# A change to a kernel

A Trainium2 kernel in raw Bass. Each change is traced through the code before it is run; then its result is given, and at the end why.

## The inputs

From the reference program:

~~~python
D_MODEL = 1024
BATCH = 1
SEQ = 512
DEPTH = 1
D_MIX = D_MODEL
ATT_WIDTH = D_MIX // 2
POOL_WIDTH = D_MIX - ATT_WIDTH
HEAD_DIM = 64
N_HEADS = ATT_WIDTH // HEAD_DIM
IDX_HEADS = 4
IDX_DIM = 64
IDX_ROPE_DIM = 32
INDEX_TOPK = 256
POOL_WINDOWS = (2, 4, 8, 16)
N_POOL_GROUPS = len(POOL_WINDOWS)
POOL_CH = POOL_WIDTH // N_POOL_GROUPS
D_FF = 2816
ROPE_THETA = 10000.0
NORM_EPS = 1e-6
Q_BLOCK = 128
IN_SPLITS = (ATT_WIDTH, ATT_WIDTH, ATT_WIDTH, IDX_HEADS * IDX_DIM, IDX_DIM, IDX_HEADS, POOL_WIDTH)
IN_COLS = sum(IN_SPLITS)
GRID_W = 64
CTX_LEN = 256
A_HEADS = 8
A_KV_HEADS = 2
A_GROUPS = A_HEADS // A_KV_HEADS
B_HEADS = 8
B_KV_HEADS = 2
B_GROUPS = B_HEADS // B_KV_HEADS
WINDOW = 128
BLOCK = 128
CONV_WIDTH = 3
LN_EPS = 1e-5
QK_EPS = 1e-6
N_MOD = 6
DEEPNORM_ALPHA = (2.0 * DEPTH) ** 0.25
DEEPNORM_BETA = (8.0 * DEPTH) ** -0.25
OFF_QA = 0
OFF_KA = OFF_QA + A_HEADS * HEAD_DIM
OFF_VA = OFF_KA + A_KV_HEADS * HEAD_DIM
OFF_QB = OFF_VA + A_KV_HEADS * HEAD_DIM
def setup_inputs(seed=0):
    out = dict(first_inputs(seed))
    for name, value in second_inputs(seed + 1).items():
        if name != "x":
            out[name + "_2"] = value
    return out
def setup_inputs(seed=0):
    import zlib
    import numpy as np
    out = dict(_drawn_inputs(seed))
    spreads = {}
    factors = {'ffn1_norm': 4.541,
     'mix_norm': 3.858,
     'q_norm': 8.0,
     'k_norm': 8.0,
     'ffn2_norm': 7.579,
     'ctx_2': 8.0,
     'c_ctx_2': 4.854,
     'b_mod_2': 6.121,
     'b_in_2': 8.0,
     'attn_sink_2': 8.0,
     'q_norm_g_2': 8.0,
     'k_norm_g_2': 8.0,
     'w_branch_a_2': 2.715,
     'w_branch_b_2': 3.194,
     'ln1_b_2': 2.873,
     'conv_b_2': 8.0,
     'ln2_b_2': 2.851}
    for name, (base, spread) in spreads.items():
        noise = np.random.default_rng([zlib.crc32(name.encode()), seed]).standard_normal(out[name].shape)
        drawn = base * np.exp(spread * noise) if base else spread * noise
        out[name] = jnp.asarray(drawn.astype(out[name].dtype))
    for name, factor in factors.items():
        out[name] = (out[name] * factor).astype(out[name].dtype)
    return out
~~~

## The kernel

This version passes the check below. Parts that the changes do not touch are left out, as marked.

~~~python
from contextlib import ExitStack
import numpy as np
import concourse.bass as bass
from concourse import mybir
F32 = mybir.dt.float32
F32R = mybir.dt.float32r
I32 = mybir.dt.int32
ALU = mybir.AluOpType
ACT = mybir.ActivationFunctionType
AX_X = mybir.AxisListType.X
P = 128
D = 1024
S = 512
# ... lines 14 to 21 left out
NH = 8
ATT = NH * DH
NKV = 2
# ... lines 25 to 39 left out
SLOTS = 4
SLAB = 8 * P
CONST = {}
_at = 0
for _name, _w in (("ident", P), ("causal", P), ("band", 7 * P), ("inv_count", 16),
                  ("cos1", ST * DH), ("sin1", ST * DH), ("cosi", ST * IDX_ROT), ("sini", ST * IDX_ROT),
                  ("cos2", ST * DH), ("sin2", ST * DH)):
    CONST[_name] = (_at, _w)
    _at += _w
N_CONST = _at
# ... lines 50 to 53 left out
def constants():
    out = np.zeros((P, N_CONST), np.float32)
    row, col = np.arange(P)[:, None], np.arange(P)[None, :]
    def put(name, value):
        a, w = CONST[name]
# ... lines 59 to 61 left out
    put("causal", np.where(col > row, neg, np.float32(0)))
    before = np.where(col >= row, np.float32(0), neg)
    after = np.where(col <= row, np.float32(0), neg)
# ... lines 65 to 82 left out
class Chain:
# ... lines 84 to 89 left out
    def loop(self, first, end, per, body):
        if first >= end:
            return
        start, links = self.n, self.links
        if end - first == 1:
            body(first)
        else:
            with self.engine.Fori(first, end) as i:
                self.n = start + (i - first) * per
                body(i)
        assert self.links - links == per, (self.links - links, per)
        self.n = start + (end - first) * per
def loop(engine, first, end, body):
    if end - first == 1:
        body(first)
    elif end > first:
        with engine.Fori(first, end) as i:
            body(i)
# ... lines 108 to 111 left out
def _build(nc, t, stack):
    stages = []
    def stage(name, slabs, width, sources):
        base = sum(s["slabs"] for s in stages)
        dmas = len(sources(0, 0))
        raw = sum(s["slabs"] // SLOTS * s["dmas"] for s in stages)
        stages.append(dict(name=name, slabs=slabs, width=width, sources=sources, base=base,
                           dmas=dmas, raw=raw, its=slabs // SLOTS))
    def kview(w):
        return w.rearrange("(k p) n -> p k n", p=P)
    def ffn(name, gate, up, up_off, down):
        for n, (f0, nf) in enumerate(PARTS_OF[name]):
            stage(f"{name}_up{n}", 2 * nf, SLAB, lambda i, j, f0=f0: [
# ... lines 125 to 128 left out
    def columns(name, w, first, n):
        stage(name, n, SLAB, lambda i, j: [(0, kview(w)[:, :, bass.ds((i * 4 + j) * P + first, P)])])
# ... lines 131 to 135 left out
    stage("ctxkv", 4, SLAB, lambda i, j: [(0, kview(w_in2)[:, 4 * (j % 2):4 * (j % 2) + 4,
# ... lines 137 to 151 left out
    stage("merge", KT, SLAB, lambda i, j: [
# ... lines 153 to 164 left out
    def sb(name, cols, dt=F32):
        return stack.enter_context(nc.sbuf_tensor(name, [P, cols], dt))
    first_byte = {}
    def region(name, cols):
        first_byte[name] = (nc.sbuf_base, cols * 4)
        return stack.enter_context(nc.sbuf_tensor(name + "_room", [P, cols], F32))
    def at(name, where, cols, dt=F32):
        room, first = where
        base, size = first_byte[room]
        assert (first + cols) * 4 <= size, (name, room)
        return nc.alloc_sbuf_tensor_at(name, [P, cols], dt, offset=base + first * 4)
    x = sb("x", KT * S)
    region("act", 2 * KT * S)
    region("hid", 2 * KT * S)
    region("free", 8320)
    region("kv", 4608)
    region("stats", 3 * S)
    actH = at("actH", ("act", 0), KT * S, F32R)
# ... lines 183 to 189 stand in the diff
    wL = at("wL", ("low", 0), SLOTS * SLAB, F32R)
    region("const", N_CONST)
    const = at("const", ("const", 0), N_CONST)
    cols = sb("cols", 4 * P)
    ones = sb("ones", P)
    gain0 = sb("gain0", KT)
    zero = sb("zero", 1)
    rB = at("rB", ("stats", 0), S)
    acc = at("acc", ("stats", S), S)
    sq = at("sq", ("stats", 2 * S), S)
    rn = sb("rn", ST)
    small = sb("small", 4 * 64)
    modc = sb("modc", 48)
    modx = sb("modx", 16)
    silu_c = sb("silu_c", 16)
    gain1 = sb("gain1", 2 * DH)
    gain2 = sb("gain2", 2 * DH)
    region("rope", 4 * ST * DH + 512)
    ropeT = at("ropeT", ("rope", 0), 4 * ST * DH)
    biasx = at("biasx", ("rope", 4 * ST * DH), 512)
    sink = sb("sink", 2 * NH)
    kHA = at("kHA", ("kv", 0), NKV * (CTX + S), F32R)
    kHB = at("kHB", ("kv", 1536), NKV * (CTX + S), F32R)
    kLA = at("kLA", ("free", 8320 - NKV * (CTX + S)), NKV * (CTX + S), F32R)
# ... lines 214 to 216 left out
    pool_head = sb("pool_head", 16)
    inv_w = sb("inv_w", len(POOL_WINDOWS))
    k_scale = sb("k_scale", ST * NH)
    ssq = sb("ssq", 64)
    stat = sb("stat", 4 * 32)
    ln_col = sb("ln_col", 2 * KT)
    ln_mean = sb("ln_mean", 4 * ST)
    ln_out = sb("ln_out", 2 * KT)
    exp_of_zero = sb("exp_of_zero", 1)
    def cv(name):
        a, w = CONST[name]
        return const[:, a:a + w]
    ident = cv("ident")
    def col(name, n):
        g, first, _ = VEC[name]
        return cols[:, bass.ds(n + (g * P + first), 1)]
    g1 = at("g1", ("free", 0), S)
    sg = at("sg", ("free", S), S)
    ur = at("ur", ("free", 2 * S), S)
    h = at("h", ("free", 3 * S), S)
    xnat = at("xnat", ("hid", 0), ST * D)
    vec_rows = at("vec_rows", ("hid", ST * D), 4 * P)
    mod_raw = at("mod_raw", ("free", 4 * S), 4096)
    mod_acc = at("mod_acc", ("free", 4 * S + 4096), 1024)
    hcH = [at("hcH0", ("kv", 4 * S), 4 * CTX, F32R), at("hcH1", ("free", 12 * S + 9 * P), 4 * CTX, F32R)]
    hcL = [at("hcL0", ("hid", 6 * S), 4 * CTX, F32R), at("hcL1", ("hid", 14 * S), 4 * CTX, F32R)]
    ctx_nat = at("ctx_nat", ("kv", 0), CT * D)
    tA = at("tA", ("free", 0), S)
    tB = at("tB", ("free", S), S)
    u_pool = at("u_pool", ("free", 2 * S), 4 * S)
    work = at("work", ("free", 6 * S), 9 * P)
    v1 = at("v1", ("free", 6 * S + 9 * P), ST * ATT)
    pool_w = at("pool_w", ("free", 10 * S + 9 * P), 4 * P)
    kctx = at("kctx", ("kv", 0), 4 * P)
    rel = at("rel", ("free", 12 * S + 9 * P), 2 * S)
    qiT = at("qiT", ("hid", 0), 4 * S)
    kiT = at("kiT", ("hid", 4 * S), S)
    rel_room = [at(f"rel_i{n}", ("hid", n * S), S) for n in (5, 6, 7, 11, 12, 13, 14, 15)]
    pi = at("pi", ("hid", KT * S), ST * IDX_COLS)
    q1 = at("q1", ("hid", 0), ST * ATT)
    k1 = at("k1", ("hid", KT * S), ST * ATT)
    qT1 = at("qT1", ("kv", 4 * P), 2 * NH * P)
    kT1 = at("kT1", ("act", 0), 4 * S)
    attn1 = at("attn1", ("free", 2 * S), ST * ATT)
    prob1 = [at(f"prob1_{n}", ("act", 8 * S + n * 768), 768) for n in range(3)]
    probT1 = at("probT1", ("act", 8 * S + 3 * 768), 2 * 768)
    prob2A = [at("prob2A0", ("low", 2 * SLAB), 640), at("prob2A1", ("free", ST * 1536), 640),
# ... lines 264 to 272 stand in the diff
    gates = at("gates", ("hid", 0), 16 * S)
    qA = at("qA", ("act", 0), NH * S, F32R)
    qB = at("qB", ("act", NH * S), NH * S, F32R)
    qA0 = at("qA0", ("const", CONST["cos1"][0]), NH * P, F32R)
    inv_rows = sb("inv_rows", 2 * P)
    attnT = at("attnT", ("free", 0), 8 * S)
    attnL = at("attnL", ("free", 0), 8 * S, F32R)
    mA = at("mA", ("free", 2 * ST * ATT), S)
    mB = at("mB", ("free", 2 * ST * ATT + S), S)
    cg = at("cg", ("free", 0), 2 * S)
    cu = at("cu", ("free", 2 * S), 2 * S)
    h3 = at("h3", ("free", 6 * S), S)
    sq2 = at("sq2", ("free", 4 * S), 2 * S)
    dev = at("dev", ("free", 10 * S), 2 * S)
    early = at("early", ("free", 7 * S), S)
    ln2_gB = at("ln2_gB", ("kv", 0), D)
    ln2_bB = at("ln2_bB", ("kv", D), D)
    out_nat = at("out_nat", ("free", 8 * S), ST * D)
    aff = at("aff", ("free", 8 * S), 2 * HS)
# ... lines 292 to 301 left out
    raw_in = [sem(f"raw_in{j}") for j in range(SLOTS)]
# ... lines 303 to 334 left out
    att_qk, q2_rot, q2_T, q2_hi, q2_lo, k2_hi = (sem(n) for n in ("att_qk", "q2_rot", "q2_T", "q2_hi", "q2_lo", "k2_hi"))
    logit, probs, prob_T, probT_a, probT_v, pv, attn_out = (sem(n) for n in (
        "logit", "probs", "prob_T", "probT_a", "probT_v", "pv", "attn_out"))
    quad_pv, inverted, attn_high, attn_low = sem("quad_pv"), sem("inverted"), sem("attn_high"), sem("attn_low")
# ... lines 339 to 352 left out
    def units1():
        for tile in range(ST):
            for head in range(NH):
                w = P * (tile + 1)
                yield dict(W=w,
                           products=[(0, [(qT1[:, ((tile % 2) * NH + head) * P:][:, 0:P],
                                           kT1[:, (head // 2) * S:(head // 2) * S + w])])], col0=0,
                           mask=cv("causal") if tile == 0 else work[:, P * (tile * (tile + 1) // 2 - 1):][:, 0:w],
# ... lines 361 to 363 left out
    def units2(q, kH, kL, v, banded):
        for tile in range(ST):
            for head in QUAD_HEADS:
# ... lines 367 to 369 left out
                if not banded:
                    blocks, pieces = list(range(CT + ST)), [(context, 512), (context + 512, 256)]
# ... lines 372 to 380 left out
                own = (qA0[:, head * P:(head + 1) * P] if banded and tile == 0 else
                       q[:, head * S + tile * P:][:, 0:P])
                for key, w in pieces:
                    products.append((at_col, [(own, kH[:, key:key + w]), (own, kL[:, key:key + w])]))
                    at_col += w
                yield dict(W=P * len(blocks), products=products, col0=first, mask=mask,
                           v=[v[:, b * NKV * DH + kv * DH:][:, 0:DH] for b in blocks], head=head, sink=banded)
    group1 = list(units1())
    group2 = list(units2(qA, kHA, kLA, vA, True)) + list(units2(qB, kHB, kLB, vB, False))
# ... lines 390 to 408 stand in the diff
    MOD_FIRST = {("f1", 2): 4, ("f2", 0): 7, ("f2", 1): 11}
    CTX_SUMS = {("f1_down0", 1, 0): 0, ("f1_up1", 0, 0): 1, ("f1_up1", 2, 0): 2, ("f1_down1", 0, 1): 3}
    ACT_BEFORE = {"f1": 0, "f2": 2 * KT, "f3": 5 * KT}
    SILU_BEFORE = {f"f{a}_up{n}": NF * (a - 1) + f0 for a in (1, 2) for n, (f0, _) in enumerate(PARTS)}
    SQUARED = [(k, 0, S) for k in range(4)] + [(k, half * HS, HS) for half in range(2) for k in range(4, KT)]
    MISC_DMAS = 7
    DVE_LOWS = 0
    PROVISIONAL = 4.0 / 3.0
    X_BANK = (4, 5, 6, 7, 2, 3, 1, 4)
    blocks_of = [u["W"] // P for u in group1 + group2]
# ... lines 419 to 426 left out
    GROUPS1, QUADS2 = len(group1) // NH, len(group2) // 4
    vec_sources = [("ffn1_norm", t["ffn1_norm"][0]), ("mix_norm", t["mix_norm"][0]), ("ffn2_norm", t["ffn2_norm"][0]),
                   ("b_mod", t["b_mod_2"][0]), ("b_gate", t["b_in_2"][0, 1536:]), ("ln1_g", t["ln1_g_2"][0]),
                   ("ln1_b", t["ln1_b_2"][0]), ("ln2_g", t["ln2_g_2"][0]), ("ln2_b", t["ln2_b_2"][0]),
                   ("c", t["c_2"][0]), ("c_ctx", t["c_ctx_2"]), ("pool_scale", t["pool_scale"][0]),
                   ("conv_b", t["conv_b_2"][0]), ("conv_w0", t["conv_w_2"][0, 0]), ("conv_w1", t["conv_w_2"][0, 1]),
                   ("conv_w2", t["conv_w_2"][0, 2])]
    VEC_DMAS = len(vec_sources) - 1
    def prob_of(n):
        if n < len(group1):
            return prob1[n % 3]
# ... lines 438 to 444 stand in the diff
    def quad_of(buf, quad):
        tiles = buf[:, quad // 8 * 4 * S:][:, 0:4 * S].rearrange("p (k s) -> p k s", s=S)
        return tiles[:, quad % 2 * 2:quad % 2 * 2 + 2, quad % 8 // 2 * P:][:, :, 0:P]
    def attended(buf, what, n):
        return tile(buf, n) if what == "tile" else quad_of(buf, n)
    def tile(buf, n, w=S):
        return buf[:, bass.ds(n * w, w)]
    def bank(b, w=512, first=0):
        return ps[:, b, first:first + w]
    def turned(n, branch):
        what, h, q = TURNS2[n]
        own, other = (lower, upper) if branch == 0 else (upper, lower)
        src = ps[own, TURN_BANK[n], :].rearrange("p (m s) -> p m s", m=2 if what == "c" else 4)
        if what == "q":
            into = (qA, qB)[branch][:].rearrange("p (m s) -> p m s", m=NH)[:, 4 * h:4 * h + 4, q * P:(q + 1) * P]
            if branch == 0 and q == 0:
                into = qA0[:].rearrange("p (m s) -> p m s", m=NH)[:, 4 * h:4 * h + 4, :]
            return src, into[own], into[other], None
        high, low = ((b[:].rearrange("p (v s) -> p v s", v=NKV)) for b in ((kHA, kHB)[branch], (kLA, kLB)[branch]))
        if what == "c":
            return src, high[own, :, 0:CTX], low[own, :, 0:CTX], high[other, :, 0:CTX]
        src = ps[own, TURN_BANK[n], :]
        return src, high[own, h, CTX:], low[own, h, CTX:], high[other, h, CTX:]
# ... lines 468 to 504 left out
    @block.sync
    def _(sp):
        def first_half_slab(half, done):
            src = stages[0]["sources"](0, 0)[0][1][:, 4 * half:4 * half + 4, :]
            sp.dma_start(raw[:, half * 512:half * 512 + 512].rearrange("p (k n) -> p k n", k=4), src).then_inc(done, 16)
        for half in range(2):
            for q in range(ST):
                sp.dma_start(xnat[:, q * D + half * 512:][:, 0:512],
                             t["x"][0, q * P:(q + 1) * P, half * 512:(half + 1) * 512]).then_inc(x_in[half * ST + q], 16)
            first_half_slab(half, (first_in, raw_in[0])[half])
# ... lines 515 to 520 stand in the diff
                    "p (k n) -> p k n", k=k)
                sp.dma_start(dst, src).then_inc(raw_in[j], 16)
        def slabs(st, first, end):
# ... lines 524 to 530 stand in the diff
                for j in range(1, SLOTS):
                    slab(st, 0, j, first=True)
                begun = 1
                sp.wait_ge(cleared, 1)
                for name, src in vec_sources[1:]:
                    g, first, n = VEC[name]
                    sp.dma_start(vec_rows[first:first + n, g * P:(g + 1) * P],
                                 src.rearrange("(r c) -> r c", c=P)).then_inc(vec_in, 16)
            if st["name"] == "q":
                sp.wait_ge(mod_cols, 7)
                sp.wait_ge(slab_done, stage_of["idx"]["base"])
                sp.dma_start(pool_w[:].rearrange("c (g d) -> c g d", g=4),
                             t["pool_w"][0].rearrange("g c d -> c g d")).then_inc(misc_in, 16)
            if st["name"] == "f2_up2":
                sp.wait_ge(mod_cols, 12)
                sp.dma_start(bias2[:], t["b_in_2"][0:1, 0:1536].broadcast_to([P, 1536])).then_inc(bias_in, 16)
            if st["name"] == "f3_up1":
                sp.wait_ge(slab_done, stage_of["f3_up0"]["base"])
                sp.dma_start(ln2_gB[:], t["ln2_g_2"].broadcast_to([P, D])).then_inc(gb_in, 16)
                sp.dma_start(ln2_bB[:], t["ln2_b_2"].broadcast_to([P, D])).then_inc(gb_in, 16)
            slabs(st, begun, st["its"])
        for n in range(2 * ST):
            q, half = n // 2, n % 2
            sp.wait_ge(fin_v, n + 1)
            sp.dma_start(t["out"][0, q * P:(q + 1) * P, half * 512:(half + 1) * 512],
                         out_nat[:, q * D + half * 512:q * D + half * 512 + 512]).then_inc(stored, 16)
        sp.wait_ge(stored, 16 * 2 * ST)
    @block.gpsimd
    def _(pool):
# ... lines 560 to 564 left out
        def lows(st, i, then=None, slots=range(SLOTS), halves=(0, 1)):
            for j in slots:
                a, w = j * SLAB, st["width"]
                for n, b in [(n, a + n * (w // 2)) for n in halves]:
                    pool.wait_ge(hi_ready, i * 8 + ((st["base"] + j) * 2 + n + 1))
                    nc.gpsimd.tensor_tensor(wL[:, b:b + w // 2], raw[:, b:b + w // 2], wH[:, b:b + w // 2].bitcast(F32),
# ... lines 571 to 613 left out
        for st in stages:
# ... lines 615 to 633 left out
            else:
                if st["name"] == "merge":
                    pool.wait_ge(q2_rot, 1)
                    pool.wait_ge(lo_ready, (st["base"]) * 2)
                    for low, half in ((kLA, upper), (kLB, lower)):
                        G.memset(low[half, :].bitcast(F32), 0.0).then_inc(low_zero, 1)
# ... lines 640 to 649 left out
                if st["name"] == "merge":
                    lows(st, 0, slots=(0, 1))
                    for n, piece in enumerate(HIGHS):
                        if piece == ("quad", 10):
                            lows(st, 0, slots=(2, 3))
                        pool.wait_ge(attn_high, n + 1)
                        G.tensor_tensor(attended(attnL, *piece), attended(attnT, *piece),
                                        attended(actH, *piece).bitcast(F32), ALU.subtract).then_inc(attn_low, 1)
# ... lines 658 to 673 left out
                loop(pool, begun, st["its"], lambda i, st=st: lows(st, i))
    @block.tensor
    def _(pe):
# ... lines 677 to 692 left out
        def feature_tiles(name, opH, opL, ready, K=KT, drained=drained_v, after=None, late=None, peel=0, during=None, tail=None,
                          first=None, paired=False):
            st = stage_of[name]
            def body(i, js=range(SLOTS)):
                for j in js:
                    pe.wait_ge(drained, i * 4 + (drain_base[name] + j - 3))
                    for k in range(K):
                        if k in (0, K // 2):
                            pe.wait_ge(lo_ready, i * 8 + ((st["base"] + j) * 2 + (1 if k == 0 else 2)))
                        if j == 0:
                            pe.wait_ge(ready[0], ready[1] + k + 1)
                        a = j * SLAB + k * P
                        mm = split_product(bank(j), wH[:, a:a + P], wL[:, a:a + P],
                                           opH[:, k * S:(k + 1) * S], opL[:, k * S:(k + 1) * S], k == 0, k == K - 1)
                        if during and (i, j, k) == (1, 0, 3):
                            during()
                        if tail and isinstance(i, int) and k < K - 1:
                            tail(j, k)
                    mm.then_inc(slab_done, 1)
                    if after and isinstance(i, int):
                        after(i, j)
                    if tail and isinstance(i, int):
                        tail(j, K - 1)
                    if late and j == 1 and not (isinstance(i, int) and i == 0):
                        late(i - 1)
            for i in range(peel):
                if i == 0 and first:
                    first()
                elif i == 0 and paired:
                    slab_pair(name, ready, K, after=after)
                    body(0, range(2, SLOTS))
                else:
                    body(i)
            loop(pe, peel, st["its"] - (1 if tail else 0), body)
            if tail:
                body(st["its"] - 1)
        def slab_pair(name, ready, K, after=None):
            st, d0 = stage_of[name], drain_base[name]
            for ks in (range(K - 1), (K - 1,)):
                for j in range(2):
                    for k in ks:
# ... lines 734 to 738 left out
                        a = j * SLAB + k * P
# ... lines 740 to 745 left out
        def token_tiles(name, width, bank0, before, after=None, tiles=None, inside=None, bank_free=None):
            st = stage_of[name]
            before()
            for j in range(SLOTS):
                for kk in range(2):
                    k, a = 2 * j + kk, j * SLAB + kk * width
# ... lines 752 to 798 left out
        def first_slabs():
# ... lines 800 to 817 left out
            for j in range(1, SLOTS):
                pe.wait_ge(lo_ready, (j + 1) * 2)
                for k in range(KT):
                    a = j * SLAB + k * P
# ... lines 822 to 836 left out
        def token_halves(name, ready, K, seen, early, hook):
            st, d0 = stage_of[name], drain_base[name]
            slab_pair(name, ready, K)
            for j in range(2, SLOTS):
                pe.wait_ge(lo_ready, (st["base"] + j + 1) * 2)
                pe.wait_ge(drained_v, d0 + j - 3)
                for k in range(K):
                    a = j * SLAB + k * P
# ... lines 845 to 848 left out
            for half in range(2):
                for j in range(SLOTS):
# ... lines 851 to 855 left out
                    for k in range(K):
                        a = j * SLAB + k * P
# ... lines 858 to 885 left out
        def third_slabs():
            st, d0 = stage_of["f3_up0"], drain_base["f3_up0"]
            for half in range(2):
                for js in ((0, 1, 2), (3,)):
                    for k in range(KT):
                        for j in js:
# ... lines 892 to 898 left out
                            a = j * SLAB + k * P
# ... lines 900 to 912 left out
        def up_down(name, hid0, first_hook, during=None):
            for n, (f0, nf) in enumerate(PARTS_OF[name]):
# ... lines 915 to 919 left out
                feature_tiles(f"{name}_up{n}", actH, actL, ready, after=hooked,
                              peel={("f2", 1): 2, ("f1", 1): 4}.get((name, n), 1 if n == 0 or sums else 0), late=sums,
                              first={("f1", 0): first_slabs, ("f3", 0): third_slabs}.get((name, n)))
# ... lines 923 to 939 left out
        def mod_sums(i, ctx_too):
            pe.wait_ge(mod_half, (i + 1) * 2)
            if not isinstance(i, int) or i > 0:
# ... lines 943 to 956 left out
        def mod_hook(name, n):
            def sums(i):
                if (name, n) == ("f1", 2) and isinstance(i, int) and i == 0:
                    pe.wait_ge(ctx_drained, KT)
                if (name, n) == ("f2", 1) and not (isinstance(i, int) and i == 0):
# ... lines 962 to 965 left out
        st = stage_of["ctxkv"]
        for j in range(SLOTS):
            pe.wait_ge(lo_ready, (st["base"] + j + 1) * 2)
            for kk in range(4):
                k, a = 4 * (j % 2) + kk, j * SLAB + kk * 256
# ... lines 971 to 988 left out
        def idx_turns():
            pe.wait_ge(idx_rot, ST)
            for q in range(ST):
                a = q * IDX_COLS
                for pair in range(2):
                    nc.tensor.transpose(bank(4 + pair, P, q * P), pi[:, a + pair * P:a + (pair + 1) * P], ident)
# ... lines 995 to 1007 left out
        st = stage_of["pool"]
        for j in range(SLOTS):
            pe.wait_ge(lo_ready, (st["base"] + j + 1) * 2)
            pe.wait_ge(drained_v, drain_base["ctxkv"] + j + 1)
            for k in range(KT):
                a = j * SLAB + k * P
# ... lines 1014 to 1039 left out
        def tile_turn(q):
            if q:
                pe.wait_ge(qk_out, 3 * q)
            for src, b in ((q1, 1), (k1, 3)):
# ... lines 1044 to 1049 left out
                for pair in range(4):
                    mm = nc.tensor.transpose(bank(b, P, pair * P), src[:, q * ATT + pair * P:][:, 0:P], ident)
# ... lines 1052 to 1100 left out
        def first_attention():
            def values(n):
                u = group1[n]
                g, head = n // NH, n % NH
                pe.wait_ge(probT_a, n + 1)
                if n == 0:
                    pe.wait_ge(drained_a, drain_base["v"] + 4)
                if V_TURNS[n + 1] > 0:
                    pe.wait_ge(probT_v, V_TURNS[n + 1])
                if head == 0 and g >= 2:
                    pe.wait_ge(attn_out, g - 1)
                for b, v in enumerate(u["v"]):
                    mm = product(bank(6 + g % 2, DH, head * DH), probT1[:, (n % 2) * 768 + b * P:][:, 0:P], v,
                                 b == 0, b == len(u["v"]) - 1)
                mm.then_inc(pv, 1)
            for n in range(len(group1)):
# ... lines 1117 to 1119 left out
                if n > 0:
                    values(n - 1)
                during1(n)
            values(len(group1) - 1)
        def logits2(u):
# ... lines 1125 to 1130 left out
            for c, pairs in group2[u]["products"]:
# ... lines 1132 to 1134 left out
        def quad_values(quad, pieces=range(2)):
            blocks = len(group2[4 * quad]["v"])
            for piece in pieces:
                quad_piece(quad, piece * (blocks // 2), (blocks // 2, blocks)[piece])
        def quad_piece(quad, first, end):
            n, pairs = len(group1) + 4 * quad + 3, (2 * quad, 2 * quad + 1)
            values = [group2[2 * i]["v"] for i in pairs]
# ... lines 1142 to 1147 left out
            for b in range(first, end):
                for half, v, i in zip((lower, upper), values, pairs):
                    product(ps[half, 6, 0:256], v[b], probT_of(i)[:, b * 256:(b + 1) * 256], b == 0, b == len(v) - 1)
            if end < len(values[0]):
                return
            pe.wait_ge(inverted, quad + 1)
            a = 96 + (quad * 4) % 32
            for m in range(2):
                for n, half in enumerate((lower, upper)):
                    mm = product(ps[half, 6, 256 + m * P:][:, 0:P], stat[:, a + 2 * n + m:][:, 0:1].broadcast_to([P, DH]),
                                 ident, True, True)
            mm.then_inc(quad_pv, 1)
        def second_attention():
            for u in range(len(group2)):
# ... lines 1162 to 1169 stand in the diff
        first_attention()
        def out1_part(j, ks):
            for k in ks:
                if j == 0 and k < 4:
                    pe.wait_ge(hid_ready, NF + 4 + k + 1)
                a = j * SLAB + k * P
                mm = split_product(bank(j), wH[:, a:a + P], wL[:, a:a + P],
                                   hidH[:, k * S:(k + 1) * S], hidL[:, k * S:(k + 1) * S], k == 4, k == 3)
            return mm
# ... lines 1179 to 1218 left out
        def first_turns(j, k):
            if (j, k) == (0, KT - 1):
                pe.wait_ge(drained_v, drain_base["merge"])
# ... lines 1222 to 1237 left out
        def merge_part(j, ks):
            for k in ks:
                if j == 0:
                    pe.wait_ge(attn_low, len(HIGHS) if k >= 6 else len(HIGHS) - 1 if k >= 4 else highs_to("tile", 3))
                a = j * SLAB + k * P
# ... lines 1243 to 1245 left out
        merge_base = stage_of["merge"]["base"]
        pe.wait_ge(logit, len(group1) + len(group2))
        pe.wait_ge(lo_ready, (merge_base + 4) * 2)
        merge_part(0, range(4))
        quad_values(QUADS2 - 1)
        merge_part(1, range(4))
        for j in range(SLOTS):
            merge_part(j, range(4, KT)).then_inc(slab_done, 1)
            if j + 2 < SLOTS:
                merge_part(j + 2, range(4))
        for j in range(SLOTS):
            pe.wait_ge(lo_ready, (merge_base + 4 + j + 1) * 2)
            pe.wait_ge(drained_v, drain_base["merge"] + j + 1)
            for k in range(KT):
                a = j * SLAB + k * P
# ... lines 1261 to 1290 left out
    def _(act):
        chain = Chain(act, a_step)
        link = chain.link
        act.dma_start(ident, t["const"][:, 0:P]).then_inc(const_in, 16)
        act.wait_ge(cleared, 1)
        act.dma_start(vec_rows[0:KT, 0:P], vec_sources[0][1].rearrange("(r c) -> r c", c=P)).then_inc(gain_in, 16)
        def load_mod(chunk, halves=range(2)):
            for half in halves:
                if not isinstance(chunk, int) or chunk > 0:
# ... lines 1300 to 1303 left out
        def split(st, i, j):
            if st is None:
                return
            a, w = j * SLAB, st["width"]
            act.wait_ge(raw_in[j], i * (16 * st["dmas"]) + 16 * (st["raw"] + st["dmas"]))
            if st["name"] != "f1_up0" or not isinstance(i, int):
                act.wait_ge(slab_done, i * 4 + (st["base"] + j - 3))
            for b in (a, a + w // 2):
                nc.scalar.activation(wH[:, b:b + w // 2], raw[:, b:b + w // 2], ACT.Copy).then_inc(hi_ready, 1)
        def slabs(name, per, drain, finish=None, unroll=False, last=None):
            st = stage_of[name]
            def body(i, then, k):
                for j in range(SLOTS):
                    drain(i, j)
                    split(then, k, j)
                if finish:
                    finish(i)
            if unroll:
                for i in range(st["its"] - 1):
                    body(i, st, i + 1)
            else:
                chain.loop(0, st["its"] - 1, per, lambda i: body(i, st, i + 1))
# ... lines 1326 to 1328 left out
            else:
                body(st["its"] - 1, nxt.get(name), 0)
# ... lines 1331 to 1334 left out
        def half_of_first_slab(half, landed):
            act.wait_ge(landed, 16)
            nc.scalar.activation(wH[:, half * 512:half * 512 + 512], raw[:, half * 512:half * 512 + 512],
# ... lines 1338 to 1353 left out
        act.dma_start(const[:, P:], t["const"][:, P:]).then_inc(tables_in, 16)
# ... lines 1355 to 1388 left out
        for n in range(len(PARTS)):
            def next_chunk(i, n=n):
                if n == 1 and i in (1, 3):
                    load_mod(3 + i // 2)
                if n == 2 and not isinstance(i, int):
# ... lines 1394 to 1402 left out
        def token_stage(name, bank0, into, width, wait=None, first=None, order=range(ST)):
            st = stage_of[name]
            for j in range(SLOTS - 1):
# ... lines 1406 to 1408 left out
            if name != "v":
                act.wait_ge(slab_done, st["base"] + SLOTS)
# ... lines 1411 to 1418 left out
            if not first:
                split(nxt[name], 0, SLOTS - 1)
# ... lines 1421 to 1430 left out
        def relus(first, end):
            for n in range(first, end):
# ... lines 1433 to 1437 left out
        for j in range(SLOTS):
# ... lines 1439 to 1465 left out
        def during1(n):
# ... lines 1467 to 1470 left out
            if n == 9:
                split(stage_of["out1"], 0, SLOTS - 1)
        def exps(n):
            act.wait_ge(logit, n + 1)
            c = n % 32
            p = prob_of(n)[:, 0:(group1 + group2)[n]["W"]]
# ... lines 1477 to 1517 left out
        def turned_high(n, branch):
            act.wait_ge(q2_T, n + 1)
            src, high, _, copy = turned(n, branch)
            nc.scalar.activation(high, src, ACT.Copy).then_inc(q2_hi, 1)
            if copy is not None:
                nc.scalar.activation(copy, src, ACT.Copy).then_inc(k2_hi, 1)
        def last_gates(i):
            gate(i, 0)
            for piece in EARLY_PARTS[0]:
                turned_high(*piece)
            split(stage_of["merge"], 0, 0)
            gate(i, 1)
            for piece in EARLY_PARTS[1]:
                turned_high(*piece)
            split(stage_of["merge"], 0, 1)
            gate(i, 2)
            nc.scalar.activation(exp_of_zero[:], zero[:], ACT.Exp).then_inc(exp_begun, 1)
        def attended_high(what, n):
            act.wait_ge(attn_out, GROUPS1 + (QUADS2 // 2 if what == "tile" else n + 1))
            act.wait_ge(att_qk, len(group1) + len(group2) // 2)
            nc.scalar.activation(attended(actH, what, n), attended(attnT, what, n), ACT.Copy).then_inc(attn_high, 1)
        def second_attention():
            def copy(u):
# ... lines 1541 to 1548 stand in the diff
                a = 64 + (quad * 4) % 32
                act.wait_ge(sink_sum, quad + 1)
                nc.scalar.activation(stat[:, a:a + 4], stat[:, a:a + 4], ACT.Exp).then_inc(sink_exp, 1)
            exps(len(group1))
# ... lines 1553 to 1564 stand in the diff
                    attended_high(*HIGHS_AT[u])
                if u in SPLIT_AT:
                    split(stage_of["merge"], 0, SPLIT_AT[u])
        nc.scalar.activation(exp_of_zero[:], zero[:], ACT.Sigmoid).then_inc(table_ready, 1)
        slabs("gates", 0, gate, last=last_gates)
        second_attention()
        attended_high("quad", QUADS2 - 1)
        act.wait_ge(drained_a, drain_base["gates"] + 16)
        nc.scalar.activation(tile(gates, 15), tile(gates, 15), ACT.Sigmoid).then_inc(late_gate, 1)
        nc.scalar.activation(exp_of_zero[:], zero[:], ACT.Sqrt).then_inc(table_ready, 1)
        slabs("merge", 0, nothing)
# ... lines 1576 to 1642 left out
        def squared(n, first=0):
# ... lines 1644 to 1652 left out
        def deviation(pair):
            act.wait_ge(fin_var, pair + 1)
            nc.scalar.activation(small[:, 16 + 2 * pair:18 + 2 * pair], small[:, 2 * pair:2 * pair + 2],
# ... lines 1656 to 1679 left out
    def _(dve):
# ... lines 1681 to 1778 left out
        def add_down(name):
            st, d0 = stage_of[name], drain_base[name]
            def body(i, hook=None):
                for j in range(SLOTS):
                    m = i * 4 + j
                    if hook:
                        hook(i, j)
                    dve.wait_ge(slab_done, i * 4 + (st["base"] + j + 1))
                    V.scalar_tensor_tensor(tile(x, m), bank(j), 0.5, tile(x, m), ALU.mult, ALU.add).then_inc(drained_v, 1)
            if name == "f1_down0":
                for i in range(2):
                    body(i, first_chunks)
            else:
                chain.loop(0, 2, 0, body)
# ... lines 1793 to 1802 left out
        def last_down(name, scale, gain, act0, hi0, sq0, acc0):
            st, d0 = stage_of[name], drain_base[name]
            link(V.memset(acc[:], 0.0))
            def body(i):
                for j in range(SLOTS):
                    m = i * 4 + j
                    dve.wait_ge(slab_done, i * 4 + (st["base"] + j + 1))
                    V.scalar_tensor_tensor(tile(x, m), bank(j), scale, tile(x, m), ALU.mult, ALU.add).then_inc(drained_v, 1)
                    dve.wait_ge(drained_v, i * 4 + (d0 + j + 1))
                    dve.wait_ge(act_hi, i * 4 + (hi0 + j + 1))
                    V.scalar_tensor_tensor(tile(actL, m), tile(x, m), col(gain, m), tile(actH, m).bitcast(F32),
                                           ALU.mult, ALU.subtract).then_inc(act_ready, 1)
                    dve.wait_ge(sq_ready, i * 4 + (sq0 + j + 1))
                    add_term(sq[:], i * 4 + (acc0 + j + 1))
            chain.loop(0, 2, 0, body)
# ... lines 1818 to 1828 left out
        def modded(name, n, i, hid0):
            chunk = i + MOD_FIRST[name, n]
            hidden(f"{name}_up{n}", i, 0, hid0)
            if not (isinstance(i, int) and i == 0):
# ... lines 1833 to 1844 left out
        def modded_part(name, n, nf, hid0):
            modded(name, n, 0, hid0)
            chain.loop(1, nf // 2, 2 * 3 + 1, lambda i: modded(name, n, i, hid0))
            mod_columns(nf // 2 - 1 + MOD_FIRST[name, n], False)
        for n, (f0, nf) in enumerate(PARTS):
# ... lines 1850 to 1856 left out
            else:
                chain.loop(0, nf // 2, 0, lambda i, f0=f0: [hidden("f1_up0", i, q, f0) for q in range(2)])
# ... lines 1859 to 1917 left out
        for n in range((ST - 1) * IDX_HEADS):
# ... lines 1919 to 1927 left out
            if head == IDX_HEADS - 1:
                link(V.tensor_tensor(m[:, q * P:], m[:, q * P:], cv("causal"), ALU.add))
        def pick(q, first=0, end=TOPK // 8):
            m, top = mask_of(q), small[:, 0:8]
            for _ in range(first, end):
                link(V.max(top, m))
                link(V.match_replace(m, top, m, TAKEN))
            if end == TOPK // 8:
# ... lines 1936 to 1963 left out
        def rest_of_v(n):
            if n == 1:
                pick(3, 5, 6)
                for q, (done, count) in ((1, (v_block, 2)), (3, (slab_done, stage_of["v"]["base"] + SLOTS))):
                    dve.wait_ge(done, count)
                    V.tensor_scalar(tile(v1, q), bank(4 + q), rn[:, q:q + 1], None, ALU.mult).then_inc(v_late, 1)
        def masked(n, src):
            u, c = (group1 + group2)[n], n % 32
# ... lines 1972 to 2005 left out
                    logits(n + 2)
                if n % NH == 1 and n > NH:
                    normalise(n // NH - 1)
                during1(n)
            normalise(GROUPS1 - 1)
        def second_attention():
            n0 = len(group1)
            def logits(u):
                masked(n0 + u, flat[:, group2[u]["col0"]:][:, 0:group2[u]["W"]])
# ... lines 2015 to 2022 stand in the diff
                a, m = (quad * 4) % 32, quad % 2 * 2
                dve.wait_ge(logit, n0 + quad * 4 + 4)
                V.tensor_tensor(stat[:, 64 + a:64 + a + 4].rearrange("p (v m) -> p v m", v=2),
                                stat[:, a:a + 4].rearrange("p (v m) -> p v m", v=2),
                                sink[:, 0:NH].rearrange("p (v m) -> p v m", v=2)[:, :, m:m + 2], ALU.add).then_inc(sink_sum, 1)
            def inverse(quad):
                a = (quad * 4) % 32
                dve.wait_ge(probs, n0 + quad * 4 + 4)
                total = stat[:, 32 + a:32 + a + 4]
                if quad < QUADS2 // 2:
                    dve.wait_ge(sink_exp, quad + 1)
                    link(V.tensor_tensor(total, total, stat[:, 64 + a:64 + a + 4], ALU.add))
                V.reciprocal(stat[:, 96 + a:96 + a + 4], total).then_inc(inverted, 1)
            def normalise(quad):
                dve.wait_ge(quad_pv, quad + 1)
                link(V.tensor_copy(inv_rows[:], bank(6, 256, 256)))
                V.tensor_tensor(quad_of(attnT, quad), bank(6, 256).rearrange("p (m s) -> p m s", m=2),
# ... lines 2040 to 2045 stand in the diff
                    logits(u + 2)
                if u % 4 == 1 and group2[u]["sink"]:
                    sink_terms(u // 4)
                if u % 4 == 3:
# ... lines 2050 to 2057 stand in the diff
            dve.wait_ge(at_hi, k + 1)
            V.tensor_tensor(tile(hidL, k), bank(AT1_BANK[k]), tile(hidH, k).bitcast(F32), ALU.subtract).then_inc(hid_ready, 1)
        last_down("out1", 1.0, "ffn2_norm", 2 * KT, 2 * KT, 2 * KT, ACC_TOTAL[1])
        row_scale(2, RMS_EPS)
        rows_spread(2)
        for n, (f0, nf) in enumerate(PARTS):
            if n == 0:
                modded_part("f2", 0, nf, NF + KT + f0)
            else:
# ... lines 2067 to 2074 left out
                chain.loop(2 if n == 1 else 0, nf // 2, 0,
# ... lines 2076 to 2078 left out
        st, d0 = stage_of["f2_down2"], drain_base["f2_down2"]
        def modulated(i):
            for j in range(SLOTS):
# ... lines 2082 to 2090 left out
        chain.loop(0, 2, 4, modulated)
# ... lines 2092 to 2104 left out
        for g in range(3):
            dve.wait_ge(slab_done, stage_of[f"proj{g}"]["base"] + SLOTS)
# ... lines 2107 to 2112 left out
        dve.wait_ge(drained_v, drain_base["merge"])
# ... lines 2114 to 2125 left out
            link(V.tensor_tensor(xb, xb, small[:, 128 + q * HB:][:, 0:HB].unsqueeze(2).broadcast_to([P, HB, DH]),
                                 ALU.mult))
            for n, first, heads in ((0, 0, NH), (1, NH, NKV)):
                last = q2_rot if q == ST - 1 and n == 1 else None
                rotate(V, link, xb[:, first:first + heads, :], tC[:, 0:heads * DH].rearrange("p (h d) -> p h d", d=DH),
                     heads, 2, DH // 4, gained(n, 0, q), gained(n, 1, q), last=last)
        def turned_low(n, branch):
            src, high, low, copy = turned(n, branch)
            dve.wait_ge(q2_hi, parts_to(n, branch))
# ... lines 2135 to 2141 stand in the diff
        dve.wait_ge(late_gate, 1)
        def merge(i):
            for j in range(SLOTS):
                m = i * 4 + j
                dve.wait_ge(slab_done, i * 4 + (stage_of["merge"]["base"] + j + 1))
                link(V.tensor_tensor(mA[:], bank(j), tile(gates, m), ALU.mult))
                V.tensor_tensor(mB[:], bank(4 + j), tile(gates, m + 8), ALU.mult).then_inc(drained_v, 1)
                dve.wait_ge(drained_v, i * 4 + (drain_base["merge"] + j + 1))
                link(V.tensor_tensor(mA[:], mA[:], mB[:], ALU.add))
# ... lines 2151 to 2153 left out
        chain.loop(0, 2, 12, merge)
# ... lines 2155 to 2168 left out
        def residual(name, gate0):
            chain.loop(0, 2, 0, lambda i: [gated_tile(name, i, j, gate0) for j in range(SLOTS)])
# ... lines 2171 to 2254 left out
        for j in range(SLOTS):
# ... lines 2256 to 2283 left out
        def conv(i, n):
# ... lines 2285 to 2287 left out
            for j in range(SLOTS):
# ... lines 2289 to 2304 left out
        for n, (f0, nf) in enumerate(PARTS3):
            chain.loop(0, nf // 2, 8, lambda i, n=n: conv(i, n))
# ... lines 2307 to 2312 left out
        for j in range(SLOTS):
# ... lines 2314 to 2333 left out
        def final_mean(pair):
            two = slice(2 * pair, 2 * pair + 2)
# ... lines 2336 to 2338 left out
            dve.wait_ge(fin_sq, 4 * pair + 2)
            link(V.scalar_tensor_tensor(m2[:, two], squares[0][:, two], LN_EPS, m2[:, two], ALU.add, ALU.subtract))
        def final_var(pair):
            two = slice(2 * pair, 2 * pair + 2)
            dve.wait_ge(fin_sq, 4 * pair + 4)
            V.tensor_tensor(var[:, two], m2[:, two], squares[1][:, two], ALU.add).then_inc(fin_var, 1)
            dve.wait_ge(fin_var, pair + 1)
# ... lines 2346 to 2351 left out
        def final_root(pair):
            two = slice(2 * pair, 2 * pair + 2)
            y, v, a = rn[:, two], var[:, two], small[:, 64:66]
            dve.wait_ge(fin_root, pair + 1)
            link(V.reciprocal(y, small[:, 16 + 2 * pair:18 + 2 * pair]))
# ... lines 2357 to 2410 left out
def kernel(**inputs):
# ... lines 2412 to 2420 left out
    t["const"] = nc.dram_tensor("in_const", (P, N_CONST), F32, kind="ExternalInput").ap()
# ... lines 2422 to 2425 left out
~~~

## The check

Each version is built for the chip and then run in the instruction-level simulator with its race detector on. The run must end, and the outputs must be finite and agree with the reference within bounds. A version can fail by a data race, a semaphore race, a deadlock, NaN or inf, wrong values, a read of memory that it has not written, or a refusal by the build. The simulator fills memory that was never written with NaN and refuses most reads of bytes that still belong to an earlier tile.

## Change 1, to the kernel above

~~~diff
--- before.py
+++ after.py
@@ -183,7 +183,8 @@
     actL = at("actL", ("act", KT * S), KT * S, F32R)
     hidH = at("hidH", ("hid", 0), KT * S, F32R)
     hidL = at("hidL", ("hid", KT * S), KT * S, F32R)
-    raw = sb("raw", SLOTS * SLAB)
+    region("raw", SLOTS * SLAB)
+    raw = at("raw", ("raw", 0), SLOTS * SLAB)
     region("high", SLOTS * SLAB)
     wH = at("wH", ("high", 0), SLOTS * SLAB, F32R)
     region("low", SLOTS * SLAB)
@@ -264,9 +265,9 @@
               at("prob2A2", ("high", 2 * SLAB), 640)]
     prob2B = [at(f"prob2B{n}", ("free", 8 * S + (n + 1) % 3 * 768), 768) for n in range(3)]
     probT2A = [at("probT2A0", ("stats", 0), 1280), at("probT2A1", ("high", 2 * SLAB + 640), 1280),
-               at("probT2A2", ("low", 2 * SLAB + 640), 1280)]
+               at("probT2A2", ("low", 2 * SLAB + 640), 1280), at("probT2A3", ("raw", 2 * SLAB), 1280)]
     probT2B = [at("probT2B0", ("stats", 0), 1536), at("probT2B1", ("kv", 0), 1536),
-               at("probT2B2", ("free", 8 * S + 3 * 768), 1536)]
+               at("probT2B2", ("free", 8 * S + 3 * 768), 1536), at("probT2B3", ("const", CONST["causal"][0]), 1536)]
     nat = at("nat", ("free", 0), ST * 1536)
     bias2 = at("bias2", ("free", ST * 1536), 1536)
     tC = at("tC", ("free", ST * 1536 + 1536), 640)
@@ -390,19 +391,20 @@
     TURNS2 = ([("c", 0, 0), ("k", 0, 0), ("q", 0, 0), ("q", 1, 0), ("k", 1, 0)]
               + [("q", h, q) for q in range(1, ST) for h in range(2)])
     TURN_BANK = [4, 5, 6, 7, 4] + 6 * [7]
-    TURN_AT = {3: 5, 5: 6, 9: 7, 11: 8, 17: 9, 19: 10}
-    EARLY_PARTS = [[(0, 0), (1, 0), (2, 0), (3, 0), (0, 1), (1, 1)], [(4, 0), (4, 1)]]
-    PARTS_AT = {0: [(2, 1)], 1: [(3, 1)], **{u: [(n, 0), (n, 1)] for u, n in TURN_AT.items()}}
-    TURN_PARTS = [piece for some in EARLY_PARTS + list(PARTS_AT.values()) for piece in some]
+    TURN_AT = {4 * m: 5 + m for m in range(6)}
+    EARLY_PARTS = [[(0, 0), (1, 0), (2, 0), (3, 0), (0, 1), (1, 1)], [(4, 0), (4, 1)], [(2, 1), (3, 1)]]
+    HIGH_PARTS_AT = {u + 1 + branch: (n, branch) for u, n in TURN_AT.items() for branch in range(2)}
+    LOW_PARTS_AT = {u + 1 + 2 * branch: (n, branch) for u, n in TURN_AT.items() for branch in range(2)}
+    TURN_PARTS = [piece for some in EARLY_PARTS for piece in some] + list(HIGH_PARTS_AT.values())
     KEYS_TO = [sum(TURNS2[n][0] != "q" for n, _ in TURN_PARTS[:e + 1]) for e in range(len(TURN_PARTS))]
     def parts_to(n, branch):
         return TURN_PARTS.index((n, branch)) + 1
     TURNED_FOR = {0: parts_to(4, 0), **{NH * q + 2 * h: parts_to(3 + 2 * q + h, 0) for q in range(1, ST) for h in range(2)},
                   4 * NH: len(TURN_PARTS)}
-    HIGHS_AT = {34: ("tile", 0), 36: ("tile", 1), 38: ("tile", 2), 40: ("tile", 3),
+    HIGHS_AT = {36: ("tile", 0), 37: ("tile", 1), 40: ("tile", 2), 41: ("tile", 3),
                 **{4 * quad + 7: ("quad", quad) for quad in range(8, 16)}}
     HIGHS = [HIGHS_AT[u] for u in sorted(HIGHS_AT)]
-    SPLIT_AT = {44: 2, 46: 3}
+    SPLIT_AT = {44: 2, 45: 3}
     def highs_to(what, n):
         return HIGHS.index((what, n)) + 1
     ACC_TOTAL = [KT, 2 * KT, 3 * KT, 5 * KT, 6 * KT]
@@ -438,7 +440,7 @@
         return (prob2A if n < 2 * len(group1) else prob2B)[(n - len(group1)) % 3]
     flat = ps[:].rearrange("p b n -> p (b n)")
     def probT_of(pair):
-        return (probT2A if pair < len(group2) // 4 else probT2B)[pair % 3]
+        return (probT2A if pair < len(group2) // 4 else probT2B)[pair % 4]
     def turned_into(u, b0, b1):
         blocks = probT_of(u // 2)[:].rearrange("p (b m s) -> p b m s", m=2, s=P)
         return blocks[:, b0:b1, u % 2, :]
@@ -515,6 +517,8 @@
         def slab(st, i, j, first=False):
             if not first:
                 sp.wait_ge(lo_ready, (i * 4 + (st["base"] + j - 3)) * 2)
+            if st["name"] == "merge" and isinstance(i, int) and i == 0 and j >= 2:
+                sp.wait_ge(quad_pv, QUADS2 // 2)
             for c, src, *rows in st["sources"](i, j):
                 k, n = src.shape[1], src.shape[2]
                 dst = raw[rows[0] if rows else slice(0, P), j * SLAB + c * P:j * SLAB + c * P + k * n].rearrange(
@@ -524,7 +528,11 @@
             def body(i):
                 for j in range(SLOTS):
                     slab(st, i, j)
-            loop(sp, first, end, body)
+            if st["name"] == "merge":
+                for i in range(first, end):
+                    body(i)
+            else:
+                loop(sp, first, end, body)
         for st in stages:
             begun = 0
             if st["name"] == "f1_up0":
@@ -1162,8 +1170,8 @@
                 if u + 2 < len(group2):
                     logits2(u + 2)
                 turn(len(group1) + u)
-                if u % 4 < 2 and u >= 4:
-                    quad_values(u // 4 - 1, (u % 4,))
+                if u % 2 == 0 and u >= 4:
+                    quad_values(u // 4 - 1, (u % 4 // 2,))
                 if u in TURN_AT:
                     turn2(TURN_AT[u])
         token_tiles("v", ATT, 4, before_v, after=first_turn, inside=first_logits)
@@ -1541,8 +1549,8 @@
                 n = len(group1) + u
                 w = BY_ACT[n]
                 act.wait_ge(prob_T, n + 1)
-                if u >= 6:
-                    act.wait_ge(quad_pv, (u // 2 - 3) // 2 + 1)
+                if u >= 8:
+                    act.wait_ge(quad_pv, (u // 2 - 4) // 2 + 1)
                 nc.scalar.activation(turned_into(u, 0, w), bank(4, w * P).rearrange("p (b s) -> p b s", s=P),
                                      ACT.Copy).then_inc(probT_a, 1)
             def sink_terms(quad):
@@ -1553,12 +1561,15 @@
             for u in range(len(group2)):
                 if u + 1 < len(group2):
                     exps(len(group1) + u + 1)
+                if u == 0:
+                    for piece in EARLY_PARTS[2]:
+                        turned_high(*piece)
                 copy(u)
-                if u == 0:
+                if u == 3:
                     act.wait_ge(slab_done, stage_of["merge"]["base"])
                     nc.scalar.activation(tile(gates, 15), bank(3), ACT.Identity, bias=col("b_gate", 15)).then_inc(drained_a, 1)
-                for piece in PARTS_AT.get(u, ()):
-                    turned_high(*piece)
+                if u in HIGH_PARTS_AT:
+                    turned_high(*HIGH_PARTS_AT[u])
                 if u % 4 == 2 and group2[u]["sink"]:
                     sink_terms(u // 4)
                 if u in HIGHS_AT:
@@ -2015,8 +2026,8 @@
             def copy(u):
                 n = n0 + u
                 dve.wait_ge(prob_T, n + 1)
-                if u >= 6:
-                    dve.wait_ge(quad_pv, (u // 2 - 3) // 2 + 1)
+                if u >= 8:
+                    dve.wait_ge(quad_pv, (u // 2 - 4) // 2 + 1)
                 V.tensor_copy(turned_into(u, BY_ACT[n], blocks_of[n]),
                               bank(5, (blocks_of[n] - BY_ACT[n]) * P).rearrange("p (b s) -> p b s", s=P)).then_inc(probT_v, 1)
             def sink_terms(quad):
@@ -2040,6 +2051,8 @@
                                 inv_rows[:].rearrange("p (m s) -> p m s", m=2), ALU.mult).then_inc(attn_out, 1)
             logits(0)
             logits(1)
+            for piece in EARLY_PARTS[2]:
+                turned_low(*piece)
             for u in range(len(group2)):
                 copy(u)
                 if u + 2 < len(group2):
@@ -2050,8 +2063,8 @@
                     inverse(u // 4)
                 if u % 4 == 2 and u > 4:
                     normalise(u // 4 - 1)
-                for piece in PARTS_AT.get(u, ()):
-                    turned_low(*piece)
+                if u in LOW_PARTS_AT:
+                    turned_low(*LOW_PARTS_AT[u])
             normalise(QUADS2 - 1)
         first_attention()
         for k in range(4):
@@ -2135,7 +2148,7 @@
             if copy is not None:
                 dve.wait_ge(k2_hi, KEYS_TO[parts_to(n, branch) - 1])
             V.tensor_tensor(low, src, high.bitcast(F32), ALU.subtract).then_inc(q2_lo, 1)
-        for some in EARLY_PARTS:
+        for some in EARLY_PARTS[:2]:
             for piece in some:
                 turned_low(*piece)
         second_attention()
~~~

### Trace

**Step 1. The hunks in order.**
- `raw` becomes a region of the same size with a named view.
- `probT2A3` is placed in `raw` at 2048..3328, and `probT2B3` in `const` from `causal`.
- `TURN_AT`, `EARLY_PARTS[2]`, `HIGH_PARTS_AT`, `LOW_PARTS_AT`, `HIGHS_AT` and `SPLIT_AT` get new trip numbers.
- `probT_of` rotates by 4.
- SP: merge slabs 2 and 3 of trip 0 wait `quad_pv` 8, and the merge loop is unrolled.
- PE: the second piece of a quad moves from trip 4q+5 to 4q+6 (bank 6).
- - ACT: `copy` waits for an equal or lower `quad_pv` count, two early turns move before `copy(0)`, and the bank 3 drain moves from u=0 to u=3.
- DVE: same `copy` wait, early lows before the loop, spread lows afterwards.

**Step 2. Sizes.** `at` asserts 3328 <= 4096 for `probT2A3`. A banded unit copies at most 5 blocks, 5*256 = 1280. In `const`, `causal` starts at 128, so `probT2B3` is 128..1664. `band` ends at 1152, `inv_count` at 1168, and `cos1` and `sin1` follow to 1680, so it fits. `ident` (0..128) stays clear. SBUF does not grow.

**Step 3. Rotation by four.** Is each buffer free when rewritten? Within one list, `probT2A` or `probT2B`, pair p reuses pair p-4, which lies in quad (p-4)//2. The wait is `(u // 2 - 4) // 2 + 1`: u=8 gives 1 (quad 0, pair 0), u=10 gives 1 (pair 1), u=12 gives 2 (pair 2), u=32 gives 7 (pair 12, quad 6), u=36 gives 8 (pair 14), u=62 gives 14 (pair 27, quad 13). Both ACT and DVE carry it. Every value matches.

**Step 4. `probT2A3` against the slabs.** The first write is u=6, the last read is pair 15 in quad 7. Could gates data still sit in raw slots 2 and 3? PE waited `lo_ready` for every gates slab before its gates matmuls, and `lo_ready` follows the Pool read, which follows `hi_ready`. `copy(6)` waits `prob_T`, behind those matmuls on PE. The merge DMAs into slots 2 and 3 now have `sp.wait_ge(quad_pv, QUADS2 // 2)`, 8, meaning quads 0..7 are read. Slots 0 and 1 do not touch columns from 2048. The wait needs an int trip, which the unrolled merge loop supplies.

**Step 5. Can that SP wait hang?** `quad_pv` reaches 8 at PE trip 34 (u//4-1 = 7, piece 1). ACT first needs raw slot 2 at u=44 and slot 3 at u=45. Slabs 0 and 1 are issued before the wait, so `last_gates` is served. Pool runs `lows` for slots 2 and 3 before quad 10; the highs ahead of it end with quad 9 at u=43. No edge comes back to PE trip 34.

**Step 6. B buffers.** Pairs 16, 17, 18, 19 take stats, `kv` 0, `free` 6400 and `const`. `kHA`, `kLA` and `prob2A1` are last read for u=31, before PE's turn of u=34 or later, and the copies wait on that turn. `probT2B3` is first written at u=38. It covers `causal`, `band` and part of `qA0` (1168..2192). `qA0` serves tile 0 only, u=0..7. The banded masks end with DVE `logits(31)` at trip 29; ACT's writes come after `logit` and `prob_T` counts that follow it. The mask of unbanded units is left out; a full-attention unit's printed products need none.

**Step 7. PE pieces and bank 6.** Quad 0: piece 0 at trip 4, piece 1 at trip 6, then `mm.then_inc(quad_pv, 1)`. DVE `normalise(0)` at its trip 6 needs that; PE trip 6 needs logits drained and `probs` of u=6, made by ACT at trip 5, and `inverted` 1 from DVE trip 3. No cycle. `copy(8)` needs `quad_pv` 1, already given. Last trips: quad 14 ends at u=62, quad 15 after the loop. The accumulation stays open one trip longer; between the pieces the printed writers are logits, banks 4 and 5, and `turn2` in bank 7, so no `first_mm` lands in bank 6. The Trainium skill's PSUM page says such a clear is confined to its own bank and written quadrants.

**Step 8. Turns.** Does any consumer precede its turn? TURNED_FOR[8] needs (5,0): turn at 0, low at DVE 1, `logits2(8)` at PE 6. [10]: turn 4, low 5, PE 8. [16]: turn 8, low 9, PE 14. [18]: 12, 13, 16. [24]: 16, 17, 22. [26]: 20, 21, 24. [32] needs all: last low at 23, PE 30. `TURN_PARTS` keeps its order on both engines, so cumulative `q2_hi` and `q2_lo` counts hold. Bank 7 reuse: low (5,1) at DVE 3 precedes turn 6 at PE 4, and DVE trip 3 needs only PE up to trip 3. The wait lines in `turn2` are left out.

**Step 9. Early parts.** DVE does `logits(0)`, `logits(1)`, then lows (2,1) and (3,1), waiting on ACT after `exps` of u=1, which needs only those two logits. ACT reaches `turned_high` before `copy(0)`, so no wait on PE trip 0 is crossed. Bank 6 upper is read well before quad 0 at PE 4, because those products wait for later copies. ACT and DVE on one part are ordered by `q2_hi`. When ACT takes (5,1) as DVE takes (5,0), the partition halves differ, and the PSUM page permits different quadrants of one bank.

**Step 10. Source overwrite.** `nat` (free 0..6144) underlies `attnT`. Quad 1 writes 1536..1664, inside nat tile 1, at DVE 10; turns 5 and 6 ran at PE 0 and 4, ordered through `quad_pv`. Quads 0..7 stay under 2048, and tiles 2 and 3 of `nat` start at 3072. Quads 8 onwards come after the last turn at 20. Closed by these positions.

**Step 11. Bank 3 drain at u=3.** Could a logit write bank 3 first, or PE wait for `drained_a` too early? Before the change this drain came after `copy(0)`, behind `logits2(2)`, so units 0..2 could not require it. Tile 0 units are 512 wide, one bank. If odd units repeat the place of u=1, bank 3 is first needed by u=9, issued at PE 7, while ACT trip 3 needs PE only to about trip 3. The `first` column and the PE wait are left out; this is the residual risk, a deadlock if u=3 needs the bank.

**Step 12. Highs.** Sorted order is t0, t1, q8, t2, t3, so `highs_to("tile", 3)` is 5. Tile 0 at ACT 36 needs `normalise(7)` at DVE 34. Quad 8 at ACT 39 needs DVE 38 and PE 38, both reachable. Slot 2 of `wH` is overwritten at u=44, after ACT waited `quad_pv` 8 at u=36. Pool writes `wL` slot 2 behind `hi_ready` from u=44.

**Step 13. Weighing.** No printed line shows a fault. The riskiest new access is `probT2A3` in live slab staging, closed by `sp.wait_ge(quad_pv, QUADS2 // 2)` on one side and `lo_ready` through PE on the other. The unseen bank 3 rotation is the main doubt, with a hang as the likeliest failure. The forecast is a pass.

Verdict before the run: it passes the check (chance of passing: 82 in 100).

### Result

The version failed with a data race.

~~~text
RaceCondition: Single-core race (core 0)
WRITE(qB_128) without proper synchronization with prior op READ(actL_50) which is PE instruction #5031, but this WRITE is only synchronized with PE instructions through #5029.
Prior Instruction I-7953 :  PE Matmult out=[dt.float32@ps_set+1536:[[4096, 128], [1, 512]]] in=[dt.float32r@actL_50_set+2048:[[4096, 128], [1, 512]], dt.float32r@wH_54_set+3584:[[4096, 128], [1, 128]]] start_tensor_calc=False stop_tensor_calc=False tile_size=(128, 128) tile_position=(0, 0) 
Current Instruction I-12815 : ACT Activation wait:S[q2_T]>=4 out=[dt.float32r@qB_128_set+264192:[[4096, 64], [512, 4], [1, 128]]] in=[dt.float32@ps_set+265728:[[4096, 64], [1, 512]], 0, 1, 0] func=ActivationFunctionType.Copy  update:S[q2_hi]++1
~~~

## Trying a fix

ACT instruction I-12815 is `turned_high(3, 1)`: it waits `q2_T` 4 and writes `qB` from column 2048, 64 partitions up. `qB` lies at `("act", NH * S)`, the bytes of `actL`. PE instruction #5031 still reads `actL` tile 4 with `wH` at 3584, slot 3, k 4, into bank 3: the last gates slab. ACT is ordered behind PE only through #5029. Formerly both branch 1 parts followed `copy(0)` and the `slab_done` wait. The hunk with `EARLY_PARTS[2]` put them ahead of both, and the wait went to u=3. The repair must finish the gates slab before (3, 1); a wait ahead of (2, 1) and (3, 1) covers both and, through `q2_hi`, the lows. Turns 5 onwards run after the slab.

~~~diff
--- before.py
+++ after.py
@@ -1563,4 +1563,5 @@
                     exps(len(group1) + u + 1)
                 if u == 0:
+                    act.wait_ge(slab_done, stage_of["merge"]["base"])
                     for piece in EARLY_PARTS[2]:
                         turned_high(*piece)
~~~

The last gates matmul raises `slab_done` to the merge base, so every `actL` read precedes both `qB` writes. No hang should follow: in the passing kernel ACT ran `copy(0)` after the same two exps, and that copy needs PE beyond the slab, so the slab needs nothing later from ACT or DVE. No count changes. What remains is the bank 3 drain at u=3, whose PE wait is not printed, and faults the race hid. A pass is expected. Chance of passing: 77 in 100.

The patched version passed the check.

The run confirms that ordering ACT behind the gates slab before (2, 1) and (3, 1) is enough; the patched version was not run on a chip. The added wait cures the fault. The two pieces keep their place ahead of `copy(0)` but no longer run ahead of the slab's end, and the same wait at u=3 is now redundant. That later turns follow the slab and that `copy(0)` needs PE beyond it were guesses at left-out lines. The bank 3 drain at u=3 passed, but not tested alone.

## Why change 1 failed

A write must be ordered after every earlier read of its bytes, whatever name the reader used; the rule comes from the message. Before the change the `prob_T` wait of `copy(0)` and the `slab_done` wait at u=0 stood ahead of both pieces. With both gone from in front, `q2_T` orders ACT behind a turn and `exps` of u=1 orders it behind the first two logits, and neither says anything of PE reads issued after them.

The Trainium skill's architecture page calls unsynchronised access to the same memory a real hazard, so a chip could read q in place of an activation; this was not run.

The trace in hindsight. Step 9 is incomplete. It says "ACT reaches `turned_high` before `copy(0)`, so no wait on PE trip 0 is crossed", which answers only whether the move can hang; the same missing wait had also kept the writes late. It checked bank reads, `q2_hi` order and quadrants, but never asked who still reads the destination `qB`.

Step 11 looked at the moved drain only for bank 3. It did not list what else had stood behind `copy(0)` and the `slab_done` wait: the `PARTS_AT` pieces (2, 1) at u=0 and (3, 1) at u=1.

The printed code gave enough to raise the question. `actL` and `qB` share one address, and `feature_tiles` takes a low operand and a `tail` hook that runs between the products of a slab. `last_gates` already copies turned pieces between `gate(i, 0)` and `gate(i, 1)`, which suggests that PE issues turns before the slabs end; the lines that place them are left out. `turned` diverts only branch 0 of q=0 to `qA0`.

Step 13 says "No printed line shows a fault" without having asked about the shared bytes. It named `probT2A3` as the riskiest access and the bank 3 drain as the main doubt; both that buffer and the drain at u=3 stay in the patched version, which passed.

To carry over. When a semaphore wait moves later on an engine, or work moves ahead of it, list every write that used to follow it and now precedes it. For each, find what other names share the destination bytes and which remaining wait covers their last read.
